# A change to a kernel

A Trainium2 kernel in raw Bass. Each change is traced through the code before it is run; then its result is given, and at the end why.

## The inputs

From the reference program:

~~~python
D_MODEL = 1024
BATCH = 1
SEQ = 256
DEPTH = 2
DEC_BATCH = 8
DEC_SEQ = 4
PAST_LEN = 256
PAGE_SIZE = 128
N_HEADS = 8
HEAD_DIM = D_MODEL // N_HEADS
IDX_HEADS = 8
IDX_DIM = 64
IDX_TOPK = 256
IDX_QBLOCK = 64
ATTN_SCALE = HEAD_DIM ** -0.5
ATTN_SPLITS = (N_HEADS * HEAD_DIM,
               2 * N_HEADS * HEAD_DIM,
               3 * N_HEADS * HEAD_DIM,
               3 * N_HEADS * HEAD_DIM + IDX_HEADS * IDX_DIM,
               3 * N_HEADS * HEAD_DIM + IDX_HEADS * IDX_DIM + IDX_DIM)
ATTN_IN = 3 * N_HEADS * HEAD_DIM + IDX_HEADS * IDX_DIM + IDX_DIM + IDX_HEADS
GM_CHUNK = 128
GM_WIDTH = D_MODEL
GM_GROUPS = 8
GM_GROUP_DIM = GM_WIDTH // GM_GROUPS
D_FF = 2816
N_EXPERTS = 8
TOP_K_EXPERTS = 2
D_FF_EXPERT = 3584
N_ATTN_LAYERS = (DEPTH + 1) // 2
N_GMLP_LAYERS = DEPTH // 2
EPS = 1e-6
NEG = -1e30
kernel_name = 'dsa_gmlp_hybrid_step'
~~~

The reference program's inputs, by name, type and shape:

~~~text
x_prompt: float32 [1, 256, 1024]
x_sample: float32 [8, 4, 1024]
cache_k: float32 [1, 20, 128, 8, 128]
cache_v: float32 [1, 20, 128, 8, 128]
cache_kidx: float32 [1, 20, 128, 64]
page_table: int32 [8, 2]
norm_mix: float32 [2, 1024]
norm_ffn: float32 [2, 1024]
attn_w_in: float32 [1, 1024, 3656]
attn_g_q: float32 [1, 128]
attn_g_k: float32 [1, 128]
attn_g_kidx: float32 [1, 64]
attn_w_out: float32 [1, 1024, 1024]
gm_w_in: float32 [1, 1024, 2048]
gm_ln_g: float32 [1, 1024]
gm_ln_b: float32 [1, 1024]
gm_w_s: float32 [1, 8, 128, 128]
gm_b_s: float32 [1, 8, 128]
gm_w_out: float32 [1, 1024, 1024]
ffn_w_gate: float32 [1, 1024, 2816]
ffn_w_up: float32 [1, 1024, 2816]
ffn_w_down: float32 [1, 2816, 1024]
moe_w_router: float32 [1, 1024, 8]
moe_w_gate: float32 [1, 8, 1024, 3584]
moe_w_up: float32 [1, 8, 1024, 3584]
moe_w_down: float32 [1, 8, 3584, 1024]
~~~

## The kernel

This version passes the check below. Parts that the changes do not touch are left out, as marked.

~~~python
# ... lines 1 to 3 stand in the diff
from concourse.alu_op_type import AluOpType as ALU
F32 = mybir.dt.float32
F32R = mybir.dt.float32r
I32 = mybir.dt.int32
ACT = mybir.ActivationFunctionType
AX = mybir.AxisListType
P = 128
D = 1024
KD = D // P
NP = 256
NSEQ, TS = 8, 4
NS = NSEQ * TS
T = NP + NS
ROWS = [P, P, NS]
H, HD = 8, 128
IH, ID = 8, 64
PAST = 256
PAGES = PAST // P
WS = PAST + TS
# ... lines 23 to 25 left out
E = 8
CH = 512
NCH = DFE // CH
SLOT = KD * CH
RING = 7
EPS = 1e-6
NEG = -1e30
MARK = -3e38
MARKED = -2e38
# ... lines 35 to 39 left out
WRING = 4
# ... lines 41 to 53 left out
class Bank:
# ... lines 55 to 57 left out
    def add(self, name, consumer):
        self.index[name] = len(self.order)
        self.order.append(consumer)
    def ap(self, name):
        return self.banks[self.index[name] % len(self.banks)]
    def full(self, name):
        return self.full_sem, self.index[name] + 1
    def freed(self, name):
        n = self.index[name]
        who = self.order[n]
        return self.freed_sem[who], self.order[:n + 1].count(who)
    def free_sem(self, name):
        return self.freed_sem[self.order[self.index[name]]]
    def room(self, engine, name):
        n = self.index[name] - len(self.banks)
        if n >= 0:
            who = self.order[n]
            engine.wait_ge(self.freed_sem[who], self.order[:n + 1].count(who))
def build(nc, a, out):
    ctx = ExitStack()
    def sem(name):
        return ctx.enter_context(nc.semaphore(name))
    def sb(name, shape, dt=F32, stack=None):
        return (stack or ctx).enter_context(nc.sbuf_tensor(name, shape, dt))
    def both(name, shape, stack=None):
# ... lines 83 to 89 stand in the diff
    iota = sb("iota", [P, P])
    epst = sb("epst", [P, 1])
    trunk = ExitStack()
    xT = sb("xT", [P, KD, T], stack=trunk)
    hT, hT_r = both("hT", [P, KD, T], trunk)
    bmask = sb("bmask", [NS, NSEQ], stack=trunk)
    rep4 = sb("rep4", [TS, NS], stack=trunk)
    gT = sb("gT", [P, 35], stack=trunk)
    rt = sb("rt", [P, T], stack=trunk)
    early = ExitStack()
    under = ExitStack()
    hE, hE_r = both("hE", [P, KD, T], under)
    under.close()
    tok = sb("tok", [P, 3, D], stack=early)
    vmask3 = sb("vmask3", [NS, TS, NSEQ], stack=early)
    vmask = sb("vmask", [NS, TS], stack=early)
    selm = sb("selm", [P, 2, NS], stack=early)
    rep32 = sb("rep32", [NS, P], stack=early)
    rep8 = sb("rep8", [IH, P], stack=early)
    small = sb("small", [35, P], stack=early)
    wi = sb("wi", [P, 2, IH], stack=early)
    wiT = sb("wiT", [IH, NS], stack=early)
    selw = sb("selw", [P, 2, NS], stack=early)
    kiT = sb("kiT", [P, T], stack=early)
    kitok = sb("kitok", [P, 3, ID], stack=early)
    sc0 = sb("sc0", [P, P], stack=early)
    sc1 = sb("sc1", [P, NP], stack=early)
    scs = sb("scs", [NS, WS], stack=early)
    m8 = sb("m8", [P, 8], stack=early)
    madd_s = sb("madd_s", [NS, PAST + NS], stack=early)
    madd_t = sb("madd_t", [NS, TS], stack=early)
    maddr = sb("maddr", [P, PAST + NS], stack=early)
# ... lines 122 to 140 stand in the diff
    rt2 = sb("rt2", [P, 2, T], stack=early)
    qkv = ExitStack()
    wde = sb("wde", [P, WRING, 1024], F32R, stack=qkv)
    qkv.close()
    KT = sb("KT", [P, 2, H, P], stack=early)
# ... lines 146 to 148 left out
    pt_i = sb("pt_i", [1, NSEQ * PAGES], I32, stack=early)
# ... lines 150 to 205 left out
    a_full, a_act, a_dve = sem("a_full"), sem("a_act"), sem("a_dve")
    b_full, b_act, b_dve = sem("b_full"), sem("b_act"), sem("b_dve")
    A = Bank(banks[0:6], a_full, {"act": a_act, "dve": a_dve})
    B = Bank(banks[6:8], b_full, {"act": b_act, "dve": b_dve})
    w_in = [sem(f"w_in{i}") for i in range(RING)]
    x_in = [sem(f"x_in{i}") for i in range(3)]
    par_in, pt_in, kip_in, gm_in, wr_in, ws_in = (sem(n) for n in
# ... lines 213 to 219 stand in the diff
    kt_free, part_used = sem("kt_free"), sem("part_used")
    stored = sem("stored")
    ln_ok, lnroot, ws_ok, wsS_ok = (sem(n) for n in ("ln_ok", "lnroot", "ws_ok", "wsS_ok"))
    mk_ok, mix_ok, ln_bad = (sem(n) for n in ("mk_ok", "mix_ok", "ln_bad"))
    moe_zero, neg_m1, ex_ok, sel_ok, items_ok = (sem(n) for n in ("moe_zero", "neg_m1", "ex_ok", "sel_ok", "items_ok"))
    d_head, d_tail, p_tail, d_used = (sem(n) for n in ("d_head", "d_tail", "p_tail", "d_used"))
    h_head, h_tail, hh_head, hh_tail = (sem(n) for n in ("h_head", "h_tail", "hh_head", "hh_tail"))
    q_head, q_tail, q_used = sem("q_head"), sem("q_tail"), sem("q_used")
    t_full, pg_full, ga_full, sc_full = (sem(n) for n in ("t_full", "pg_full", "ga_full", "sc_full"))
    heTh_ok, xgh_ok, hoh_ok, yh_ok = (sem(n) for n in ("heTh_ok", "xgh_ok", "hoh_ok", "yh_ok"))
    sg_ok, he_ok, heT_ok, xg_ok, pickT_ok, y_ok, pick_ok, sc_ok = (sem(n) for n in
        ("sg_ok", "he_ok", "heT_ok", "xg_ok", "pickT_ok", "y_ok", "pick_ok", "sc_ok"))
    NU = 6
    unit_tile = [0, 0, 1, 1, 1, 1]
# ... lines 234 to 259 stand in the diff
            A.add(("v", m, half), "act")
    for m in range(3):
        for half in range(2):
            A.add(("kt", m, half), "act")
    B.add("st", "act")
    B.add("stn", "act")
    NPG = NSEQ * PAGES
# ... lines 267 to 336 left out
        last = min(4 * i + 3, NFB - 1)
# ... lines 338 to 352 left out
    def w3(name, n=CH, k=KD, ring=ring):
        return ring[slot[name]][:, 0:k * n].rearrange("p (k f) -> p k f", k=k)
# ... lines 355 to 370 left out
    VQ0 = first_of["v", 0]
    FD0, GV0, GU0, GO0 = (first_of[t] for t in (("fd", 0, 0), ("gv", 0), ("gu", 0), ("go", 0)))
    def in_tile(n, ring=ring):
# ... lines 374 to 377 left out
        return w3(tile, width, ring=ring)[:, :, P * q:P * q + P]
# ... lines 379 to 390 left out
    def half_of(g, h, ring=ring):
# ... lines 392 to 406 left out
    x_prompt, x_sample = a["x_prompt"][0], a["x_sample"].rearrange("b t d -> (b t) d")
    n_pool = a["cache_k"].shape[1]
# ... lines 409 to 415 left out
    o_ki = (out["kidx_prompt"][0].rearrange("n s d -> (n s) d"),
# ... lines 417 to 419 left out
    def rows_of(pair, m):
        return pair[0][P * m:P * m + P, :] if m < 2 else pair[1]
    block = ctx.enter_context(nc.Block())
    @block.sync
    def _(sp):
        sp.dma_start(pt_i[0:1, :], a["page_table"].rearrange("(o b) n -> o (b n)", o=1)).then_inc(pt_in, 16)
# ... lines 426 to 439 stand in the diff
            elif name == "kiwi":
                t = tile_cols(s, SMALLW)
                sp.dma_start(t[:, :, 0:ID], cols(w_att, KI0, ID)).then_inc(got, 16)
                sp.dma_start(t[:, :, ID:2 * ID], cols(w_att, KI0, ID)).then_inc(got, 16)
                sp.dma_start(t[:, :, 2 * ID:SMALLW], cols(w_att, WI0, IH)).then_inc(got, 16)
            elif name[0] in ("q", "k", "v"):
# ... lines 446 to 454 stand in the diff
                    sp.dma_start(ring[s][:, D * j:D * j + D], src).then_inc(got, 16)
            elif name[0] == "wo":
                sp.dma_start(tile_cols(s, CH), cols(w_o, CH * name[1], CH)).then_inc(got, 16)
            elif name[0] in ("fg", "fu"):
                w = w_fg if name[0] == "fg" else w_fu
                width = min(CH, DFF - CH * name[1])
                sp.dma_start(tile_cols(s, width), cols(w, CH * name[1], width)).then_inc(got, 16)
            elif name[0] == "fd":
                _, half, part = name
                k = min(8, NFB - 8 * part)
                src = w_fd[1024 * part:1024 * part + P * k, CH * half:CH * half + CH]
                sp.dma_start(ring[s][:, 0:k * CH].rearrange("p (k f) -> p k f", k=k),
                             src.rearrange("(k p) f -> p k f", p=P)).then_inc(got, 16)
            elif name[0] in ("gv", "gu"):
                c0 = (D if name[0] == "gv" else 0) + CH * name[1]
                sp.dma_start(tile_cols(s, CH), cols(w_gi, c0, CH)).then_inc(got, 16)
            elif name[0] == "go":
                sp.dma_start(tile_cols(s, CH), cols(w_go, CH * name[1], CH)).then_inc(got, 16)
        def expert_tile(e, g, kind, c):
            s, got = expert_slot(g), w_in[expert_slot(g)]
            if kind != DOWN:
                w = a["moe_w_gate" if kind == GATE else "moe_w_up"][0]
                src = w[bass.ds(e, 1), :, CH * c:CH * c + CH].rearrange("o (k p) f -> p (o k) f", p=P)
                sp.dma_start(tile_cols(s, CH), src).then_inc(got, 16)
# ... lines 479 to 483 left out
        for g, (kind, c) in enumerate(PRO + BODY):
            if g < RING:
                sp.wait_ge(*stream[N0 + g - RING][1])
            else:
                sp.wait_ge(q_used, U0 + 2 * (g - RING + 1))
            expert_tile(c // NCH, g, kind, c % NCH)
        sp.wait_ge(items_ok, 1)
# ... lines 491 to 500 left out
    def _(pool):
        done = [0]
        def link(ins):
            done[0] += 1
            ins.then_inc(pchain, 1)
            pool.wait_ge(pchain, done[0])
# ... lines 507 to 514 left out
        select(ident[:], ALU.not_equal, 1.0, 0, [[-1, P]], 1).then_inc(const, 1)
# ... lines 516 to 526 left out
        select(rep4[:].rearrange("k (b t) -> k b t", t=TS), ALU.not_equal, 1.0, 0, [[0, NSEQ], [-1, TS]], 1)
        select(upper[:], ALU.is_ge, 0.0, -1, [[1, P]], -1)
        select(bmask[:], ALU.is_ge, 0.0, 0, [[-TS, NSEQ]], 1)
        link(select(vmask3[:], ALU.is_ge, 0.0, 0, [[-1, TS], [-TS, NSEQ]], 1))
        select(bmask[:], ALU.is_ge, 0.0, TS - 1, [[TS, NSEQ]], -1)
        select(vmask3[:], ALU.is_ge, 0.0, TS - 1, [[0, TS], [TS, NSEQ]], -1)
# ... lines 533 to 556 stand in the diff
        select(sc1[:], ALU.is_ge, NEG, P, [[-1, NP]], 1).then_inc(masked, 1)
        pool.wait_ge(*A.freed(("wst", 1)))
        select(wsT[:], ALU.is_ge, 0.0, 0, [[0, 8], [1, P]], -1).then_inc(ws_ok, 1)
        pool.wait_ge(*A.freed(("go", KD - 1)))
# ... lines 561 to 564 left out
    def _(act):
        nonlocal N_STORED
        done = [0]
        def link(ins):
            done[0] += 1
            ins.then_inc(achain, 1)
            act.wait_ge(achain, done[0])
        def copy(dst, src):
            return nc.scalar.activation(dst, src, ACT.Copy)
        def store(dst, src):
            nonlocal N_STORED
            N_STORED += 1
            act.dma_start(dst, src).then_inc(stored, 16)
        split = [0]
        def heads_before(stop):
            while split[0] < stop:
                n = split[0]
                act.wait_ge(*arrived_at[quarters[n][0]])
                ahead, first = (WRING, 0) if n < F0 else (WD, F0)
                if n >= first + ahead:
                    act.wait_ge(d_used, n - ahead + 1)
                copy(its_heads(n), in_tile(n)).then_inc(d_head, 1)
                split[0] += 1
        def h_heads(ready, seen, src=hL):
            for c in range(KD):
                act.wait_ge(ready, seen + c + 1)
                copy(hT_r[:, c, :], src[:, c, :]).then_inc(h_head, 1)
        start_counters(act, pickT_ok)
        act.dma_start(tok[:, 0, :], x_prompt[0:P, :]).then_inc(x_in[0], 16)
        for r, w in enumerate((a["norm_mix"][0], a["norm_ffn"][0], a["norm_mix"][1], a["norm_ffn"][1])):
            act.dma_start(small[8 * r:8 * r + 8, :], w.rearrange("(c p) -> c p", p=P)).then_inc(par_in, 16)
        act.dma_start(small[32:33, :], a["attn_g_q"]).then_inc(par_in, 16)
# ... lines 597 to 621 stand in the diff
                h, r = 2 * p + j, slice(ID * j, ID * j + ID)
# ... lines 623 to 660 stand in the diff
                act.wait_ge(*B.full(("qkn", j)))
                if j >= 2:
# ... lines 663 to 668 stand in the diff
            for m in range(3):
                r = ROWS[m]
                copy(tok[0:r, m, CH * half:CH * half + CH], A.ap(("v", m, half))[0:r, :]).then_inc(a_act, 1)
        act.wait_ge(*A.freed(("v", 2, 1)))
        for m in range(3):
            store(rows_of(o_v, m), tok[0:ROWS[m], m, :])
        for m in range(3):
            for half in range(2):
                act.wait_ge(*A.full(("kt", m, half)))
                r = ROWS[m]
                copy(ktok[0:r, m, CH * half:CH * half + CH], A.ap(("kt", m, half))[0:r, :]).then_inc(a_act, 1)
# ... lines 680 to 689 left out
        def take_kt(n):
# ... lines 691 to 693 left out
            copy(KT[:, n % 2, 0:4, :], A.ap(("ktr", n, 0))[:].rearrange("p (h s) -> p h s", h=4)).then_inc(a_act, 1)
        take_kt(0)
        for b in range(NSEQ):
# ... lines 697 to 699 left out
            if 1 <= b <= NU:
# ... lines 701 to 704 left out
                copy(PT[:, u % 2, :], A.ap(("pt", u))[:]).then_inc(a_act, 1)
# ... lines 706 to 783 left out
        for m in range(3):
            act.wait_ge(neg_m1, m + 1)
            nc.scalar.activation(ex[0:ROWS[m], m, :], lg[0:ROWS[m], m, 0:E], ACT.Exp,
                                 bias=cden[0:ROWS[m], m, 0:1]).then_inc(ex_ok, 1)
# ... lines 788 to 853 left out
    def _(dve):
        v = nc.vector
        done = [0]
        def link(ins):
            done[0] += 1
            ins.then_inc(chain, 1)
            dve.wait_ge(chain, done[0])
# ... lines 861 to 868 left out
        def h_tail_of(c):
            turned[0] += 1
            dve.wait_ge(h_head, turned[0])
            v.tensor_tensor(hL_r[:, c, :], hL[:, c, :], hT_r[:, c, :].bitcast(F32), ALU.subtract).then_inc(h_tail, 1)
        def norm(n, xt_ready, dst=None):
            if xt_ready:
                dve.wait_ge(*xt_ready)
            v.tensor_tensor(hT[:, 4:8, :], xT[:, 4:8, :], xT[:, 4:8, :], ALU.mult).then_inc(sq_dve, 1)
            dve.wait_ge(*B.freed(("ssq", n)))
            link(v.reciprocal(rt[:], rt[:]))
            for c in range(KD):
                v.scalar_tensor_tensor(out=(hT if dst is None else dst)[:, c, :], in0=xT[:, c, :],
                                       scalar=gT[:, 8 * n + c:8 * n + c + 1],
                                       in1=rt[:], op0=ALU.mult, op1=ALU.mult).then_inc(h_ready, 1)
                if dst is hL and c >= 1:
                    h_tail_of(c - 1)
            if dst is hL:
                h_tail_of(KD - 1)
# ... lines 887 to 900 stand in the diff
                h, r = 2 * p + j, slice(ID * j, ID * j + ID)
# ... lines 902 to 943 stand in the diff
                link(v.max(m8[0:NS, :], scs[:]))
                if last:
                    link(v.memset(m8[0:NS, 1:8], MARK))
                link(v.match_replace(scs[:], m8[0:NS, :], scs[:], MARK))
                yield
            dve.wait_ge(masked, 1)
            for scx in (sc0, sc1):
                for r in range(TOPK_P // 8):
                    link(v.max(m8[:], scx[:]))
                    link(v.match_replace(scx[:], m8[:], scx[:], MARK))
                    yield
            v.tensor_scalar(sc0[:], sc0[:], MARKED, NEG, ALU.is_gt, ALU.mult).then_inc(smask_ok, 1)
            v.tensor_scalar(sc1[:], sc1[:], MARKED, NEG, ALU.is_gt, ALU.mult).then_inc(smask_ok, 1)
            link(v.tensor_scalar(scs[:], scs[:], MARKED, NEG, ALU.is_gt, ALU.mult))
            link(v.tensor_tensor(scs[:, PAST:WS], scs[:, PAST:WS], madd_t[:], ALU.min))
            v.tensor_copy(madd_s[:, 0:PAST], scs[:, 0:PAST])
            link(v.tensor_scalar(scs[:, PAST:WS], scs[:, PAST:WS], NEG, None, ALU.subtract))
            own = madd_s[:, PAST:PAST + NS].rearrange("p (b t) -> p b t", t=TS)
            link(v.tensor_tensor(own, scs[:, PAST:WS].unsqueeze(1).broadcast_to([NS, NSEQ, TS]),
# ... lines 963 to 978 stand in the diff
                next(choosing, None)
        for _ in choosing:
            pass
        def softmax_in(u, rows, nh, w, bank, mask):
            half = sm[0:rows, u % 2, 0:nh * w].rearrange("p (h w) -> p h w", h=nh)
            if u >= 2:
                dve.wait_ge(*A.full(("pt", u - 2) if u - 2 < NU else ("spt", u - 2 - NU)))
            v.tensor_tensor(half, bank[0:rows, 0:nh * w].rearrange("p (h w) -> p h w", h=nh),
                            mask.unsqueeze(1).broadcast_to([rows, nh, w]), ALU.add).then_inc(a_dve, 1)
# ... lines 988 to 993 left out
        def softmax_out(u, rows, nh, w, half):
            dve.wait_ge(exp_ok, u + 1)
            link(v.reciprocal(st[0:rows, 2 * (u % 2) + 1, 4:4 + nh], st[0:rows, 2 * (u % 2) + 1, 0:nh]))
            v.tensor_tensor(half, half, st[0:rows, 2 * (u % 2) + 1, 4:4 + nh].unsqueeze(2).broadcast_to([rows, nh, w]),
                            ALU.mult).then_inc(p_ok, 1)
        def take_kt(n):
# ... lines 1000 to 1002 left out
            v.tensor_copy(KT[:, n % 2, 4:8, :], A.ap(("ktr", n, 1))[:].rearrange("p (h s) -> p h s", h=4))\
             .then_inc(a_dve, 1)
# ... lines 1005 to 1056 left out
        for m in range(3):
# ... lines 1058 to 1064 left out
            ins = v.bn_aggr(mv[0:r, m, 0:2], bn[0:r, m, :])
# ... lines 1066 to 1107 left out
        v.tensor_copy(lg[:, 0:2, 0:E], A.ap("rt")[:, 0:2 * E].rearrange("p (m e) -> p m e", m=2))
        v.tensor_copy(lg[0:NS, 2, 0:E], A.ap("rt")[0:NS, 2 * E:3 * E]).then_inc(a_dve, 1)
        dve.wait_ge(*A.freed("rt"))
        for m in range(3):
# ... lines 1112 to 1116 left out
            ins = v.tensor_scalar(sel[0:r, m, :], wk[0:r, m, 0:E], MARKED, None, ALU.is_lt)
# ... lines 1118 to 1218 left out
    def _(pe):
        mm = nc.tensor.matmul
        tr = nc.tensor.transpose
        def weights(name):
            pe.wait_ge(*arrived_at[name])
        def ssq(n):
            B.room(pe, ("ssq", n))
            pe.wait_ge(sq_act, n + 1)
            pe.wait_ge(sq_dve, n + 1)
            for c in range(KD):
                last = mm(B.ap(("ssq", n))[:, 0:T], ones[:], hT[:, c, :], start=(c == 0), stop=(c == KD - 1))
            last.then_inc(b_full, 1)
        def project(group, tile, col, ready, rhs=hT, k=KD, width=P, ncols=T):
            A.room(pe, group)
            for c in range(k):
                if ready is not None:
                    pe.wait_ge(ready[0], ready[1] + c)
                last = mm(A.ap(group)[0:width, 0:ncols], tile[:, c, col:col + width], rhs[:, c, 0:ncols],
                          start=(c == 0), stop=(c == k - 1))
            last.then_inc(a_full, 1)
# ... lines 1239 to 1244 left out
        def project_split(group, n, tails, ready=None):
# ... lines 1246 to 1254 left out
            last.then_inc(a_full, 1)
        def to_tokens(group, src, m, half, ready):
# ... lines 1257 to 1261 left out
            last.then_inc(a_full, 1)
        def project_tokens_split(name, half, n0, tails, seen=None):
            for m in range(3):
                A.room(pe, (name, m, half))
            for q in range(QU):
                pe.wait_ge(*its_tails_ready(n0 + q))
                if seen is not None:
                    pe.wait_ge(h_tail, seen + 2 * q + 2)
                w_h, w_l = its_heads(n0 + q), in_tile(n0 + q, ring_r)
                for m in range(3):
# ... lines 1272 to 1277 left out
                    if q == QU - 1:
                        last.then_inc(a_full, 1)
                read.then_inc(d_used, 1)
        start_counters(pe, q_used)
        pe.wait_ge(const, 1)
        pe.wait_ge(par_in, 16 * 8)
        tr(A.ap("par")[:, 0:35], small[:], ident[0:35, 0:35]).then_inc(a_full, 1)
        for m in range(3):
            pe.wait_ge(x_in[m], 16)
        for c in range(KD):
            A.room(pe, ("xt", c))
            for m in range(3):
# ... lines 1290 to 1299 stand in the diff
        A.room(pe, "wi")
        for m in range(2):
            for c in range(KD):
                mm(A.ap("wi")[:, IH * m:IH * m + IH], hE[:, c, P * m:P * m + P], kw[:, c, 2 * ID:SMALLW],
                   start=(c == 0), stop=(c == KD - 1))
        for c in range(KD):
            last = mm(A.ap("wi")[0:IH, 64:64 + NS], kw[:, c, 2 * ID:SMALLW], hE[:, c, NP:T],
# ... lines 1307 to 1318 stand in the diff
            for j in range(4):
# ... lines 1320 to 1358 stand in the diff
            mm(B.ap(("qkn", n))[:, 0:T], ones[:], sq2[:, n % 2, :], start=True, stop=True).then_inc(b_full, 1)
        for n in range(16):
# ... lines 1361 to 1366 stand in the diff
        for m in range(3):
            for half in range(2):
                to_tokens(("kt", m, half), kT, m, half, A.freed(("qk", 15)))
        def keys_turn(n):
            weights(("kp", n // 4))
            page = ring[slot[("kp", n // 4)]][:, D * (n % 4):D * (n % 4) + D]
            for q in range(2):
# ... lines 1374 to 1377 left out
                last.then_inc(a_full, 1)
        def keys_dot(n):
            b, pg = n // 2, n % 2
# ... lines 1381 to 1386 left out
            if n == NPG - 1:
                last.then_inc(b_full, 1)
# ... lines 1389 to 1393 left out
        for b in range(NSEQ):
            if b < NU:
# ... lines 1396 to 1400 left out
                last.then_inc(a_full, 1)
# ... lines 1402 to 1661 left out
def kernel(**inputs):
# ... lines 1663 to 1666 left out
    arrays, ins, outs = {}, {}, {}
    for name in INS:
        x = np.ascontiguousarray(inputs[name])
        arrays[f"in_{name}"] = x
        ins[name] = nc.dram_tensor(f"in_{name}", x.shape, mybir.dt.from_np(x.dtype), kind="ExternalInput").ap()
    for name, shape in OUTS.items():
        outs[name] = nc.dram_tensor(f"out_{name}", shape, F32, kind="ExternalOutput").ap()
# ... lines 1674 to 1677 left out
~~~

## The check

Each version is built for the chip and then run in the instruction-level simulator with its race detector on. The run must end, and the outputs must be finite and agree with the reference within bounds. A version can fail by a data race, a semaphore race, a deadlock, NaN or inf, wrong values, a read of memory that it has not written, or a refusal by the build. The simulator fills memory that was never written with NaN and refuses most reads of bytes that still belong to an earlier tile. The race detector takes semaphore waits and drains, with what follows from them, as order. Queue order serves between TensorE's matmuls and transposes, except in the row-tile case below; on another engine it does not order a compute instruction's write after an earlier compute instruction's read, whatever the distance. It also counts as data races, when nothing orders them, two engines on one PSUM bank and 32-partition quadrant, reads included; two matmuls from different row tiles of one tiling mode into one bank and quadrant; and two Pool instructions in which different Q7 cores both read or both write the same 16 partitions, the cores being counted from each operand's start partition. A wait on an engine's compute instruction covers its earlier compute instructions. Most reads of SBUF or PSUM bytes last written under another tensor's name are refused, padding included.

## Change 1, to the kernel above

~~~diff
--- before.py
+++ after.py
@@ -1,3 +1,4 @@
+import itertools
 from contextlib import ExitStack
 import concourse.bass as bass
 from concourse import mybir
@@ -83,7 +84,19 @@
         with ExitStack() as under:
             bits12 = sb(name + "_r", shape, F32R, stack=under)
         return sb(name, shape, stack=stack), bits12
-    ring, ring_r = zip(*(both(f"ring{i}", [P, SLOT]) for i in range(RING)))
+    rings = [both(f"ring{i}", [P, SLOT]) for i in range(RING - 2)]
+    idx = ExitStack()
+    qiz = sb("qiz", [P, IH, T], stack=idx)
+    qix = sb("qix", [P, NSEQ, IH, TS], stack=idx)
+    kipT = sb("kipT", [P, NSEQ * PAGES, P], stack=idx)
+    kip = sb("kip", [P, NSEQ * PAGES, 2, ID], stack=idx)
+    kisq = sb("kisq", [P, T], stack=idx)
+    rls = sb("rls", [P, 2, WS], stack=idx)
+    selm4 = sb("selm4", [P, 2, NS, IH], stack=idx)
+    idx.close()
+    assert IH * T + NSEQ * NS + 2 * NSEQ * PAGES * P + T + 2 * WS + 2 * NS * IH <= 2 * SLOT
+    rings += [both(f"ring{i}", [P, SLOT]) for i in range(RING - 2, RING)]
+    ring, ring_r = zip(*rings)
     ident = sb("ident", [P, P])
     ones = sb("ones", [P, P])
     upper = sb("upper", [P, P])
@@ -122,19 +135,11 @@
     big = sb("big", [P, 6 * CH], stack=early)
     rl = big[:].rearrange("p (g c) -> p g c", g=6)
     ktok = big[:].rearrange("p (m c) -> p m c", m=3)
+    kieps = big[:, KD * T:KD * T + T]
+    hN = big[:, 0:KD * T].rearrange("p (k t) -> p k t", k=KD)
     stS = big[:, 0:CH]
     stN = big[0:NS, CH:CH + H * NS]
     sPT = big[:, 2 * CH:2 * CH + 6 * P].rearrange("p (g c) -> p g c", g=2)
-    idx = ExitStack()
-    qiz = sb("qiz", [P, IH, T], stack=idx)
-    qix = sb("qix", [P, NSEQ, IH, TS], stack=idx)
-    kip = sb("kip", [P, NSEQ * PAGES, 2, ID], stack=idx)
-    kipT = sb("kipT", [P, NSEQ * PAGES, P], stack=idx)
-    kip0 = sb("kip0", [P, NSEQ * PAGES, ID], stack=idx)
-    kisq = sb("kisq", [P, T], stack=idx)
-    rls = sb("rls", [P, 2, WS], stack=idx)
-    selm4 = sb("selm4", [P, 2, NS, IH], stack=idx)
-    idx.close()
     qT = sb("qT", [P, H, T], stack=early)
     kT = sb("kT", [P, H, T], stack=early)
     sq2 = sb("sq2", [P, 2, T], stack=early)
@@ -213,7 +218,8 @@
         ("par_in", "pt_in", "kip_in", "gm_in", "wr_in", "ws_in"))
     const, zeros, chain, achain, pchain = (sem(n) for n in ("const", "zeros", "chain", "achain", "pchain"))
     sq_act, sq_dve, root, h_ready = (sem(n) for n in ("sq_act", "sq_dve", "root", "h_ready"))
-    par_ok, kisq_ok, kiroot, kiT_ok, kip2_ok = (sem(n) for n in ("par_ok", "kisq_ok", "kiroot", "kiT_ok", "kip2_ok"))
+    par_ok, kisq_ok, kiroot, kiT_ok, kip2_ok, kieps_ok = (sem(n) for n in ("par_ok", "kisq_ok", "kiroot", "kiT_ok", "kip2_ok", "kieps_ok"))
+    hg_ready = sem("hg_ready")
     score_ok, masked, smask_ok, selw_ok = (sem(n) for n in ("score_ok", "masked", "smask_ok", "selw_ok"))
     qsq, qroot, qk_ok = (sem(n) for n in ("qsq", "qroot", "qk_ok"))
     neg_ok, exp_ok, p_ok = (sem(n) for n in ("neg_ok", "exp_ok", "p_ok"))
@@ -234,26 +240,29 @@
     unit_heads = [range(0, 4), range(4, 8), range(0, 2), range(2, 4), range(4, 6), range(6, 8)]
     A.add("par", "dve")
     for c in range(KD):
-        A.add(("xt", c), "act" if c % 2 == 0 else "dve")
+        A.add(("xt", c), "dve")
     B.add(("ssq", 0), "act")
     for p in range(4):
         A.add(("qi", p), "act" if p % 2 == 0 else "dve")
     A.add("ki", "dve")
     A.add("wi", "dve")
     B.add("kissq", "act")
-    A.add("wrep", "dve")
     for q in range(4):
         A.add(("kipt", q), "act")
-    A.add("kio", "act")
-    for g in range(2):
-        A.add(("iss", g), "act")
-    A.add("isel", "dve")
-    for g in range(6):
-        A.add(("is", g), "act")
     for n in range(16):
         A.add(("qk", n), "dve")
         if n:
             B.add(("qkn", n - 1), "act")
+        if n == 0:
+            A.add("wrep", "dve")
+            A.add("kio", "act")
+            for g in range(2):
+                A.add(("iss", g), "act")
+        elif n < 4:
+            if n == 1:
+                A.add("isel", "dve")
+            for g in range(2 * n - 2, 2 * n):
+                A.add(("is", g), "act")
     B.add(("qkn", 15), "act")
     for half in range(2):
         for m in range(3):
@@ -426,14 +435,21 @@
         for m in range(1, 3):
             src = x_prompt[P * m:P * m + P, :] if m < 2 else x_sample
             sp.dma_start(tok[0:ROWS[m], m, :], src).then_inc(x_in[m], 16)
-        pages = None
         for n, (name, _) in enumerate(stream):
             if n >= RING:
                 sp.wait_ge(*stream[n - RING][1])
             if n == 1:
                 sp.wait_ge(par_in, 16 * 8)
             if n == 3:
-                sp.wait_ge(kip_in, 16 * NSEQ * PAGES)
+                sp.wait_ge(pt_in, 16)
+                for j in range(NSEQ * PAGES):
+                    pg = sp.value_load(pt_i[0:1, j:j + 1], min_val=0, max_val=n_pool - 1)
+                    sp.dma_start(kip[:, j, 0, :], a["cache_kidx"][0][bass.ds(pg, 1), :, :].rearrange("o s d -> (o s) d"))\
+                      .then_inc(kip_in, 16)
+            if n == RING - 2:
+                sp.wait_ge(*A.full(("is", 5)))
+                sp.wait_ge(*A.freed("wrep"))
+                sp.wait_ge(*A.freed("isel"))
             s, got = n % RING, w_in[n % RING]
             if name == "qi":
                 sp.dma_start(tile_cols(s, CH), cols(w_att, QI0, CH)).then_inc(got, 16)
@@ -446,9 +462,6 @@
                 c0 = {"q": Q0, "k": K0, "v": V0}[name[0]] + CH * name[1]
                 sp.dma_start(tile_cols(s, CH), cols(w_att, c0, CH)).then_inc(got, 16)
             elif name[0] in ("kp", "vp"):
-                if pages is None:
-                    sp.wait_ge(pt_in, 16)
-                    pages = True
                 for j in range(2 * PAGES):
                     pg = sp.value_load(pt_i[0:1, 4 * name[1] + j:4 * name[1] + j + 1], min_val=0, max_val=n_pool - 1)
                     src = cache[name[0]][bass.ds(pg, 1), :, :].rearrange("o s c -> (o s) c")
@@ -533,24 +546,17 @@
         nc.gpsimd.iota(iota[:], [[1, P]], base=0, channel_multiplier=0,
                        allow_small_or_imprecise_dtypes=True).then_inc(const, 1)
         pool.wait_ge(kip_in, 16 * NSEQ * PAGES)
-        for j in range(2):
-            last = nc.gpsimd.tensor_copy(kip[:, :, j, :], kip0[:, :, :])
-        last.then_inc(kip2_ok, 1)
+        nc.gpsimd.tensor_copy(kip[:, :, 1, :], kip[:, :, 0, :]).then_inc(kip2_ok, 1)
         def tail_of(n):
             pool.wait_ge(d_head, n + 1)
             nc.gpsimd.tensor_tensor(in_tile(n, ring_r), in_tile(n), its_heads(n).bitcast(F32), ALU.subtract)\
               .then_inc(p_tail, 1)
-        pool.wait_ge(*A.full("wi"))
-        for c in range(KD):
-            pool.wait_ge(h_head, c + 1)
-            nc.gpsimd.tensor_tensor(hE_r[:, c, :], hE[:, c, :], hT_r[:, c, :].bitcast(F32), ALU.subtract)\
-              .then_inc(h_tail, 1)
-        for n in range(7):
+        for n in range(13):
             tail_of(n)
         pool.wait_ge(score_ok, 2)
         select(sc0[:], ALU.is_ge, NEG, 0, [[-1, P]], 1)
         select(sc1[:], ALU.is_ge, NEG, P, [[-1, NP]], 1).then_inc(masked, 1)
-        for n in range(7, VQ0):
+        for n in range(13, VQ0):
             tail_of(n)
         pool.wait_ge(smask_ok, 2)
         select(sc0[:], ALU.is_ge, NEG, 0, [[-1, P]], 1)
@@ -597,25 +603,18 @@
         act.dma_start(small[33:34, :], a["attn_g_k"]).then_inc(par_in, 16)
         act.dma_start(small[34:35, 0:ID], a["attn_g_kidx"]).then_inc(par_in, 16)
         act.dma_start(small[34:35, ID:P], a["attn_g_kidx"]).then_inc(par_in, 16)
-        act.wait_ge(pt_in, 16)
-        for j in range(NSEQ * PAGES):
-            pg = act.value_load(pt_i[0:1, j:j + 1], min_val=0, max_val=n_pool - 1)
-            act.dma_start(kip0[:, j, :], a["cache_kidx"][0][bass.ds(pg, 1), :, :].rearrange("o s d -> (o s) d"))\
-               .then_inc(kip_in, 16)
         def squares_and_root(n, xt_ready):
             act.wait_ge(*xt_ready)
             nc.scalar.activation(hT[:, 0:4, :], xT[:, 0:4, :], ACT.Square).then_inc(sq_act, 1)
             act.wait_ge(*B.full(("ssq", n)))
             nc.scalar.activation(rt[:], B.ap(("ssq", n))[:, 0:T], ACT.Sqrt, bias=epst[:, 0:1], scale=1.0 / D)\
               .then_inc(b_act, 1)
-        for c in range(0, KD, 2):
-            act.wait_ge(*A.full(("xt", c)))
-            copy(xT[:, c, :], A.ap(("xt", c))[:, 0:T]).then_inc(a_act, 1)
-        act.wait_ge(const, 1)
-        act.wait_ge(*A.freed(("xt", KD - 2)))
-        squares_and_root(0, A.freed(("xt", KD - 1)))
+        act.wait_ge(*A.freed(("xt", 3)))
+        nc.scalar.activation(hT[:, 0:4, :], xT[:, 0:4, :], ACT.Square)
+        act.wait_ge(*A.freed(("xt", KD - 1)))
+        nc.scalar.activation(hT[:, 4:8, :], xT[:, 4:8, :], ACT.Square).then_inc(sq_act, 1)
         act.wait_ge(zeros, 1)
-        for p in (0, 2):
+        def take_qi(p):
             act.wait_ge(*A.full(("qi", p)))
             bank = A.ap(("qi", p))
             for j in range(2):
@@ -623,38 +622,45 @@
                 copy(qiz[r, h, :], bank[r, 0:T])
                 last = copy(qix[r, :, h, :], bank[r, NP:T].rearrange("p (b t) -> p b t", t=TS))
             last.then_inc(a_act, 1)
+        take_qi(0)
+        act.wait_ge(*B.full(("ssq", 0)))
+        nc.scalar.activation(rt[:], B.ap(("ssq", 0))[:, 0:T], ACT.Sqrt, bias=epst[:, 0:1], scale=1.0 / D)\
+          .then_inc(b_act, 1)
+        take_qi(2)
+        act.wait_ge(sq_dve, 1)
+        h_heads(h_ready, 0, hN)
+        heads_before(2)
         act.wait_ge(*A.full("ki"))
         nc.scalar.activation(kisq[:], A.ap("ki")[:, 0:T], ACT.Square).then_inc(kisq_ok, 1)
         act.wait_ge(*B.full("kissq"))
-        act.wait_ge(h_ready, KD)
-        nc.scalar.activation(rt[:], B.ap("kissq")[:, 0:T], ACT.Sqrt, bias=epst[:, 0:1], scale=1.0 / P)\
-          .then_inc(b_act, 1)
+        nc.scalar.activation(rt[:], B.ap("kissq")[:, 0:T], ACT.Sqrt, scale=1.0 / P).then_inc(b_act, 1)
+        heads_before(3)
         for q in range(4):
             act.wait_ge(*A.full(("kipt", q)))
             copy(kipT[:, 4 * q:4 * q + 4, :], A.ap(("kipt", q))[:].rearrange("p (a s) -> p a s", a=4)).then_inc(a_act, 1)
-        act.wait_ge(*A.full("kio"))
-        kio = A.ap("kio")[:, 0:3 * P].rearrange("p (m d) -> p m d", m=3)
-        copy(kitok[:, 0:2, :], kio[:, 0:2, 0:ID])
-        copy(kitok[0:NS, 2, :], kio[0:NS, 2, 0:ID]).then_inc(a_act, 1)
-        act.wait_ge(*A.freed("kio"))
-        for m in range(3):
-            store(rows_of(o_ki, m), kitok[0:ROWS[m], m, :])
-        for g in range(2):
-            act.wait_ge(*A.full(("iss", g)))
-            nc.scalar.activation(rls[:, g, :], A.ap(("iss", g))[:, 0:WS], ACT.Relu, scale=ID ** -0.5).then_inc(a_act, 1)
-        h_heads(h_ready, 0, hE)
-        act.wait_ge(*A.full("isel"))
-        for g in range(6):
-            if g < WRING:
-                heads_before(g + 1)
-            act.wait_ge(*A.full(("is", g)))
-            nc.scalar.activation(rl[:, g, :], A.ap(("is", g))[:], ACT.Relu, scale=ID ** -0.5).then_inc(a_act, 1)
+        def take_indexer(n):
+            if n == 0:
+                act.wait_ge(*A.full("kio"))
+                kio = A.ap("kio")[:, 0:3 * P].rearrange("p (m d) -> p m d", m=3)
+                copy(kitok[:, 0:2, :], kio[:, 0:2, 0:ID])
+                copy(kitok[0:NS, 2, :], kio[0:NS, 2, 0:ID]).then_inc(a_act, 1)
+                for g in range(2):
+                    act.wait_ge(*A.full(("iss", g)))
+                    nc.scalar.activation(rls[:, g, :], A.ap(("iss", g))[:, 0:WS], ACT.Relu, scale=ID ** -0.5)\
+                      .then_inc(a_act, 1)
+            else:
+                act.wait_ge(h_tail, KD)
+                for g in range(2 * n - 2, 2 * n):
+                    act.wait_ge(*A.full(("is", g)))
+                    nc.scalar.activation(rl[:, g, :], A.ap(("is", g))[:], ACT.Relu, scale=ID ** -0.5).then_inc(a_act, 1)
         for n in range(17):
             if n < 16:
                 act.wait_ge(*A.full(("qk", n)))
                 if n >= 2:
                     act.wait_ge(*B.full(("qkn", n - 2)))
                 nc.scalar.activation(sq2[:, n % 2, :], A.ap(("qk", n))[:, 0:T], ACT.Square).then_inc(qsq, 1)
+                if n < 4:
+                    take_indexer(n)
                 heads_before(n + 1 + WRING)
             if n >= 1:
                 j = n - 1
@@ -663,6 +669,10 @@
                     act.wait_ge(*A.freed(("qk", j - 2)))
                 nc.scalar.activation(rt2[:, j % 2, :], B.ap(("qkn", j))[:, 0:T], ACT.Sqrt, bias=epst[:, 0:1],
                                      scale=1.0 / HD).then_inc(b_act, 1)
+            if n == 4:
+                act.wait_ge(*A.freed("kio"))
+                for m in range(3):
+                    store(rows_of(o_ki, m), kitok[0:ROWS[m], m, :])
         heads_before(F0)
         act.wait_ge(*A.full(("v", 2, 1)))
         for half in range(2):
@@ -887,14 +897,22 @@
         start_counters(dve, sc_ok, y_ok)
         dve.wait_ge(*A.full("par"))
         v.tensor_copy(gT[:], A.ap("par")[:, 0:35]).then_inc(a_dve, 1)
-        for c in range(1, KD, 2):
+        for c in range(KD):
             dve.wait_ge(*A.full(("xt", c)))
+            if c == 0:
+                dve.wait_ge(*A.freed("par"))
+            v.tensor_scalar(hE[:, c, :], A.ap(("xt", c))[:, 0:T], gT[:, c:c + 1], None, ALU.mult).then_inc(hg_ready, 1)
             v.tensor_copy(xT[:, c, :], A.ap(("xt", c))[:, 0:T]).then_inc(a_dve, 1)
-        dve.wait_ge(*A.freed(("xt", KD - 1)))
-        dve.wait_ge(*A.full(("xt", KD - 1)))
-        norm(0, A.freed(("xt", KD - 2)), hE)
+        dve.wait_ge(const, 2)
+        link(v.tensor_reduce(selm[:], selm4[:], AX.X, ALU.add))
+        link(v.tensor_reduce(vmask[:], vmask3[:], AX.X, ALU.add))
+        link(v.tensor_scalar(madd_t[:], vmask[:], 1.0, -NEG, ALU.subtract, ALU.mult))
+        dve.wait_ge(sq_act, 1)
+        link(v.tensor_tensor(hT[:, 0:4, :], hT[:, 0:4, :], hT[:, 4:8, :], ALU.add))
+        link(v.tensor_tensor(hT[:, 0:2, :], hT[:, 0:2, :], hT[:, 2:4, :], ALU.add))
+        v.tensor_tensor(hT[:, 0, :], hT[:, 0, :], hT[:, 1, :], ALU.add).then_inc(sq_dve, 1)
         dve.wait_ge(zeros, 1)
-        for p in (1, 3):
+        def take_qi(p):
             dve.wait_ge(*A.full(("qi", p)))
             bank = A.ap(("qi", p))
             for j in range(2):
@@ -902,42 +920,58 @@
                 v.tensor_copy(qiz[r, h, :], bank[r, 0:T])
                 last = v.tensor_copy(qix[r, :, h, :], bank[r, NP:T].rearrange("p (b t) -> p b t", t=TS))
             last.then_inc(a_dve, 1)
+        take_qi(1)
+        dve.wait_ge(*B.freed(("ssq", 0)))
+        v.scalar_tensor_tensor(out=kieps[:], in0=rt[:], scalar=EPS * P, in1=rt[:], op0=ALU.mult, op1=ALU.mult)\
+         .then_inc(kieps_ok, 1)
+        dve.wait_ge(kieps_ok, 1)
+        link(v.reciprocal(rt[:], rt[:]))
+        for c in range(KD):
+            v.tensor_tensor(hN[:, c, :], hE[:, c, :], rt[:], ALU.mult).then_inc(h_ready, 1)
+        take_qi(3)
         dve.wait_ge(*B.freed("kissq"))
         link(v.reciprocal(rt[:], rt[:]))
         v.scalar_tensor_tensor(out=kiT[:], in0=A.ap("ki")[:, 0:T], scalar=gT[:, 34:35], in1=rt[:],
                                op0=ALU.mult, op1=ALU.mult).then_inc(a_dve, 1)
         dve.wait_ge(*A.full("wi"))
+        for c in range(KD):
+            dve.wait_ge(h_head, c + 1)
+            v.tensor_tensor(hE_r[:, c, :], hN[:, c, :], hT_r[:, c, :].bitcast(F32), ALU.subtract).then_inc(h_tail, 1)
         v.tensor_scalar(wi[:], A.ap("wi")[:, 0:2 * IH].rearrange("p (m h) -> p m h", m=2), IH ** -0.5, None, ALU.mult)
         v.tensor_scalar(wiT[:], A.ap("wi")[0:IH, 64:64 + NS], IH ** -0.5, None, ALU.mult).then_inc(a_dve, 1)
-        dve.wait_ge(const, 2)
-        link(v.tensor_reduce(selm[:], selm4[:], AX.X, ALU.add))
-        link(v.tensor_reduce(vmask[:], vmask3[:], AX.X, ALU.add))
-        dve.wait_ge(*A.full("wrep"))
-        v.tensor_tensor(selw[:, 0, :], selm[:, 0, :], A.ap("wrep")[:, 0:NS], ALU.mult)
-        v.tensor_tensor(selw[:, 1, :], selm[:, 1, :], A.ap("wrep")[:, 0:NS], ALU.mult).then_inc(a_dve, 1)
-        dve.wait_ge(*A.full("isel"))
-        v.tensor_copy(scs[:], A.ap("isel")[0:NS, 0:WS]).then_inc(a_dve, 1)
-        dve.wait_ge(*A.freed("isel"))
-        link(v.tensor_tensor(scs[:, PAST:WS], scs[:, PAST:WS], vmask[:], ALU.mult))
-        link(v.tensor_scalar(madd_t[:], vmask[:], 1.0, -NEG, ALU.subtract, ALU.mult))
-        link(v.tensor_tensor(scs[:, PAST:WS], scs[:, PAST:WS], madd_t[:], ALU.add))
-        for i, scx in ((0, sc0), (1, sc1)):
-            w = P * (i + 1)
-            per = CH // w
-            for h in range(IH):
-                g, j = (h // per, h % per) if i == 0 else (2 + h // per, h % per)
-                if j == 0:
-                    dve.wait_ge(*A.freed(("is", g)))
-                src = rl[:, g, w * j:w * j + w]
-                if h == 0:
-                    ins = v.tensor_scalar(scx[:], src, wi[:, i, h:h + 1], None, ALU.mult)
-                else:
-                    ins = v.scalar_tensor_tensor(out=scx[:], in0=src, scalar=wi[:, i, h:h + 1], in1=scx[:],
-                                                 op0=ALU.mult, op1=ALU.add)
-                if h == IH - 1:
-                    ins.then_inc(score_ok, 1)
-                else:
-                    link(ins)
+        dve.wait_ge(*A.freed("wi"))
+        def take_indexer(n):
+            if n == 0:
+                dve.wait_ge(*A.full("wrep"))
+                v.tensor_tensor(selw[:, 0, :], selm[:, 0, :], A.ap("wrep")[:, 0:NS], ALU.mult)
+                v.tensor_tensor(selw[:, 1, :], selm[:, 1, :], A.ap("wrep")[:, 0:NS], ALU.mult).then_inc(a_dve, 1)
+            elif n == 1:
+                dve.wait_ge(*A.full("isel"))
+                v.tensor_copy(scs[:], A.ap("isel")[0:NS, 0:WS]).then_inc(a_dve, 1)
+                dve.wait_ge(*A.freed("isel"))
+                link(v.tensor_tensor(scs[:, PAST:WS], scs[:, PAST:WS], vmask[:], ALU.mult))
+                link(v.tensor_tensor(scs[:, PAST:WS], scs[:, PAST:WS], madd_t[:], ALU.add))
+        def scores():
+            for i, scx in ((0, sc0), (1, sc1)):
+                w = P * (i + 1)
+                per = CH // w
+                for h in range(IH):
+                    g, j = (h // per, h % per) if i == 0 else (2 + h // per, h % per)
+                    if j == 0:
+                        dve.wait_ge(*A.freed(("is", g)))
+                    src = rl[:, g, w * j:w * j + w]
+                    if h == 0:
+                        ins = v.tensor_scalar(scx[:], src, wi[:, i, h:h + 1], None, ALU.mult)
+                    else:
+                        ins = v.scalar_tensor_tensor(out=scx[:], in0=src, scalar=wi[:, i, h:h + 1], in1=scx[:],
+                                                     op0=ALU.mult, op1=ALU.add)
+                    if h == IH - 1:
+                        ins.then_inc(score_ok, 1)
+                        dve.wait_ge(score_ok, i + 1)
+                    else:
+                        link(ins)
+                    if h % 2:
+                        yield
         def rounds():
             for r in range(TOPK_S // 8 + 1):
                 last = r == TOPK_S // 8
@@ -963,16 +997,20 @@
                                  bmask[:].unsqueeze(2).broadcast_to([NS, NSEQ, TS]), ALU.mult))
             v.tensor_scalar(madd_s[:, PAST:PAST + NS], madd_s[:, PAST:PAST + NS], NEG, None, ALU.add).then_inc(mk_ok, 1)
             yield
-        choosing = rounds()
+        choosing = itertools.chain(scores(), rounds())
+        take_indexer(0)
         for n in range(16):
             dve.wait_ge(*B.freed(("qkn", n)))
             link(v.reciprocal(rt2[:, n % 2, :], rt2[:, n % 2, :]))
             dst, g = (qT, 32) if n < 8 else (kT, 33)
             v.scalar_tensor_tensor(out=dst[:, n % 8, :], in0=A.ap(("qk", n))[:, 0:T], scalar=gT[:, g:g + 1],
                                    in1=rt2[:, n % 2, :], op0=ALU.mult, op1=ALU.mult).then_inc(a_dve, 1)
+            if n == 0:
+                take_indexer(1)
             if n + WRING >= VQ0:
                 tails_before(n + 1 + WRING)
-            next(choosing, None)
+            if n >= 3:
+                next(choosing, None)
         for n in range(VQ0 + WRING, F0):
             tails_before(n + 1)
             for _ in range(3):
@@ -1290,10 +1328,13 @@
                 r = ROWS[m]
                 last = tr(A.ap(("xt", c))[:, P * m:P * m + r], tok[0:r, m, P * c:P * c + P], ident[0:r, 0:r])
             last.then_inc(a_full, 1)
-        ssq(0)
         weights("qi")
         for p in range(4):
-            project(("qi", p), w3("qi"), P * p, (h_ready, 1) if p == 0 else None, hE)
+            project(("qi", p), w3("qi"), P * p, (hg_ready, 1) if p == 0 else None, hE)
+            if p == 1:
+                B.room(pe, ("ssq", 0))
+                pe.wait_ge(sq_dve, 1)
+                mm(B.ap(("ssq", 0))[:, 0:T], ones[:], hT[:, 0, :], start=True, stop=True).then_inc(b_full, 1)
         weights("kiwi")
         kw = w3("kiwi", SMALLW)
         project("ki", kw, 0, None, hE)
@@ -1307,12 +1348,10 @@
                       start=(c == 0), stop=(c == KD - 1))
         last.then_inc(a_full, 1)
         B.room(pe, "kissq")
+        pe.wait_ge(kieps_ok, 1)
+        mm(B.ap("kissq")[:, 0:T], ident[:], kieps[:], start=True, stop=False)
         pe.wait_ge(kisq_ok, 1)
-        mm(B.ap("kissq")[:, 0:T], ones[:], kisq[:], start=True, stop=True).then_inc(b_full, 1)
-        A.room(pe, "wrep")
-        pe.wait_ge(*A.freed("wi"))
-        pe.wait_ge(const, 2)
-        mm(A.ap("wrep")[:, 0:NS], rep8[:], wiT[:], start=True, stop=True).then_inc(a_full, 1)
+        mm(B.ap("kissq")[:, 0:T], ones[:], kisq[:], start=False, stop=True).then_inc(b_full, 1)
         pe.wait_ge(kip2_ok, 1)
         for q in range(4):
             A.room(pe, ("kipt", q))
@@ -1320,39 +1359,48 @@
                 last = tr(A.ap(("kipt", q))[:, P * j:P * j + P],
                           kip[:, 4 * q + j, :, :].rearrange("p a d -> p (a d)"), ident[:])
             last.then_inc(a_full, 1)
-        A.room(pe, "kio")
-        pe.wait_ge(*A.freed("ki"))
-        for m in range(3):
-            last = tr(A.ap("kio")[0:ROWS[m], P * m:P * m + P], kiT[:, P * m:P * m + ROWS[m]], ident[:])
-        last.then_inc(a_full, 1)
-        pe.wait_ge(*A.freed(("qi", 2)))
-        pe.wait_ge(*A.freed(("qi", 3)))
-        for g in range(2):
-            A.room(pe, ("iss", g))
-            for j in range(4):
-                b = 4 * g + j
-                rows = A.ap(("iss", g))[NS * j:NS * j + NS, :]
-                q = qix[:, b, :, :].rearrange("p h t -> p (h t)")
-                pe.wait_ge(*A.freed(("kipt", b // 2)))
-                mm(rows[:, 0:PAST], q, kipT[:, 2 * b:2 * b + 2, :].rearrange("p a s -> p (a s)"), start=True, stop=True)
-                last = mm(rows[:, PAST:WS], q, kiT[:, NP + TS * b:NP + TS * b + TS], start=True, stop=True)
-            last.then_inc(a_full, 1)
-        A.room(pe, "isel")
-        pe.wait_ge(*A.freed("wrep"))
-        for g in range(2):
-            pe.wait_ge(*A.freed(("iss", g)))
-            last = mm(A.ap("isel")[0:NS, 0:WS], selw[:, g, :], rls[:, g, :], start=(g == 0), stop=(g == 1))
-        last.then_inc(a_full, 1)
-        for g in range(6):
-            A.room(pe, ("is", g))
-            i = 0 if g < 2 else 1
-            w = P * (i + 1)
-            per = CH // w
-            for j in range(per):
-                h = (g if i == 0 else g - 2) * per + j
-                last = mm(A.ap(("is", g))[:, w * j:w * j + w], qiz[:, h, P * i:P * i + P], kiT[:, 0:w],
-                          start=True, stop=True)
-            last.then_inc(a_full, 1)
+        def indexer(n):
+            if n == 0:
+                A.room(pe, "wrep")
+                pe.wait_ge(*A.freed("wi"))
+                pe.wait_ge(const, 2)
+                mm(A.ap("wrep")[:, 0:NS], rep8[:], wiT[:], start=True, stop=True).then_inc(a_full, 1)
+                A.room(pe, "kio")
+                pe.wait_ge(*A.freed("ki"))
+                for m in range(3):
+                    last = tr(A.ap("kio")[0:ROWS[m], P * m:P * m + P], kiT[:, P * m:P * m + ROWS[m]], ident[:])
+                last.then_inc(a_full, 1)
+                pe.wait_ge(*A.freed(("qi", 2)))
+                pe.wait_ge(*A.freed(("qi", 3)))
+                for g in range(2):
+                    A.room(pe, ("iss", g))
+                    for j in range(4):
+                        b = 4 * g + j
+                        rows = A.ap(("iss", g))[NS * j:NS * j + NS, :]
+                        q = qix[:, b, :, :].rearrange("p h t -> p (h t)")
+                        pe.wait_ge(*A.freed(("kipt", b // 2)))
+                        mm(rows[:, 0:PAST], q, kipT[:, 2 * b:2 * b + 2, :].rearrange("p a s -> p (a s)"),
+                           start=True, stop=True)
+                        last = mm(rows[:, PAST:WS], q, kiT[:, NP + TS * b:NP + TS * b + TS], start=True, stop=True)
+                    last.then_inc(a_full, 1)
+                return
+            if n == 1:
+                A.room(pe, "isel")
+                pe.wait_ge(*A.freed("wrep"))
+                for g in range(2):
+                    pe.wait_ge(*A.freed(("iss", g)))
+                    last = mm(A.ap("isel")[0:NS, 0:WS], selw[:, g, :], rls[:, g, :], start=(g == 0), stop=(g == 1))
+                last.then_inc(a_full, 1)
+            for g in range(2 * n - 2, 2 * n):
+                A.room(pe, ("is", g))
+                i = 0 if g < 2 else 1
+                w = P * (i + 1)
+                per = CH // w
+                for j in range(per):
+                    h = (g if i == 0 else g - 2) * per + j
+                    last = mm(A.ap(("is", g))[:, w * j:w * j + w], qiz[:, h, P * i:P * i + P], kiT[:, 0:w],
+                              start=True, stop=True)
+                last.then_inc(a_full, 1)
         def head_ssq(n):
             B.room(pe, ("qkn", n))
             pe.wait_ge(qsq, n + 1)
@@ -1361,6 +1409,8 @@
             project_split(("qk", n), n, hE_r, 1 if n == 0 else None)
             if n:
                 head_ssq(n - 1)
+            if n < 4:
+                indexer(n)
         head_ssq(15)
         for half in range(2):
             project_tokens_split("v", half, VQ0 + QU * half, hE_r)
~~~

### Trace

1. Hunks in order.
   - `itertools` import.
   - Rings 0 to 4 are made first; `qiz`, `qix`, `kipT`, `kip`, `kisq`, `rls`, `selm4` move under rings 5 and 6.
   - `kieps` and `hN` become views of `big`; `kip0` goes.
   - New semaphores `kieps_ok`, `hg_ready`.
   - Bank A order: all `xt` go to dve; `wrep`, `kio`, `iss`, `isel`, `is` are interleaved with `qk` 0 to 3.
   - SP: the `kip` loads sit before stream entry 3; entry 5 waits for the indexer.
   - Pool: one `kip` copy; h tails removed; tail loops split at 13.
   - ACT: squares, `take_qi`, h heads from `hN`, `take_indexer` inside the qk loop.
   - DVE: `hE` = xT times gain, square sums, `hN`, h tails, `take_indexer`, `scores()` generator.
   - PE: `qi` 0 and 1 before the ssq matmul, two-part `kissq`, `indexer(n)` after each of the first four `project_split`.

2. Space and names under rings 5 and 6. The elements are IH*T = 2304, qix 256, kipT 2048, kip 2048, kisq 288, rls 520, selm4 512, in all 7976, against 2*SLOT = 8192. The assert's terms give 2304 + 256 + 4096 + 288 + 520 + 512 = 7976, the same total. Are the bytes overwritten too early? SP at n == 5 waits `A.full(("is", 5))`, `A.freed("wrep")` and `A.freed("isel")`. The `is` matmuls are the last readers of `qiz`, so the idea holds if those waits can be met.

3. `big` views. `hN` takes columns 0 to 2303 and `kieps` 2304 to 2591, within 3072. Does ACT overwrite `hN` through `rl` while DVE reads it? `act.wait_ge(h_tail, KD)` precedes the first `rl` write, and the tails are the last DVE readers of `hN`. Closed there.

4. `rt` and `hT`. ACT writes `rt` for `kissq` after `h_heads(h_ready, 0, hN)`, which waited h_ready up to 8, so DVE's reads of the first root have finished. `kieps_ok` orders the read of `rt` before the in-place reciprocal. `hT_r` is written by ACT after `B.full(("ssq", 0))`, so the ones matmul has read `hT[:, 0, :]`. These close.

5. `hE` to `hE_r`. DVE writes `hE_r` after `A.full("wi")`, and PE's reads of `hE` (qi, ki, wi) come before that increment in its queue. DVE's own read of `hE` for `hN` is covered by h_ready, then ACT's h_head. Closed. The removed `act.wait_ge(const, 1)` is replaced through `zeros` and through PE's `const` wait behind `B.full(("ssq", 0))`; where `epst` is written is left out.

6. `kissq`. The `ident` matmul has start=True, the `ones` matmul start=False, both into one bank from TensorE; the Trainium skill says the first matmul clears the written bits and the next one adds. The bank is B index 1 of two, with no room wait. Fine.

7. Bank A numbering with six banks. par 0; xt 1 to 8; qi 9 to 12; ki 13; wi 14; kipt 15 to 18; ("qk", 0) 19; wrep 20; kio 21; iss 22, 23; ("qk", 1) 24; isel 25; is 0, 1 at 26, 27; ("qk", 2) 28.

8. DVE-consumed entries in that order: par 1, xt up to 9, qi 1 and 3 up to 11, ki 12, wi 13, ("qk", 0) 14, wrep 15, ("qk", 1) 16, isel 17. So `A.freed("wrep")` means a_dve >= 15, and `A.freed(("qk", 0))` means 14.

9. What does DVE really increment? par 1, xt 9, qi 1 makes 10, qi 3 makes 11, kiT makes 12, wiT makes 13. Then `take_indexer(0)` runs before `for n in range(16)`, and its `selw[:, 1, :]` write gives 14. The qk 0 write would give 15. DVE consumes wrep before qk 0, the reverse of the list. The count for wrep is therefore reached only once qk 0 is also freed.

10. Can DVE free qk 0? At n = 0 it first does `dve.wait_ge(*B.freed(("qkn", 0)))`. B order is ssq 0, kissq, qkn 0, all act, so this is b_act >= 3. The first two increments are the ssq and kissq roots. The third is ACT's Sqrt for j = 0, in the loop trip n = 1.

11. ACT's trip n = 0: waits ("qk", 0), squares, then `take_indexer(0)` needs kio and iss, which PE's `indexer(0)` gives; rooms there are wi, kipt 0, 1 and 2, all freed. `heads_before(5)` waits d_used 1, given by `project_split` 0. No stop here. Trip n = 1: waits ("qk", 1), squares, then `if n < 4: take_indexer(n)`, which waits `A.full(("is", 0))`, a_full >= 27. Only after that does the code reach `j = n - 1` and the Sqrt that raises b_act to 3.

12. PE for n = 1: project 1, whose room is kipt 3; `head_ssq(0)` waits qsq 1 and goes through; then `indexer(1)`. `A.room(pe, "isel")` is 25 - 6 = 19, qk 0, a_dve >= 14, already met by wrep's increment. Next comes `pe.wait_ge(*A.freed("wrep"))`, a_dve >= 15. The value stands at 14. The `is` matmuls that raise a_full to 27 come after this wait in the same queue.

13. Is there another source for the fifteenth a_dve increment? The DVE code between `take_indexer(0)` and the qk 0 write has only the wait, a linked reciprocal and the `.then_inc(a_dve, 1)`. Pool, ACT and SP do not touch a_dve in the printed lines. Had the counts matched, the room of isel would have asked for qk 0 freed as well, so the circle stands with either numbering.

14. The circle: PE waits a_dve 15 from DVE's qk 0; DVE waits b_act 3 from ACT's root in trip 1; ACT waits a_full 27 from PE's `is` 0. SP at entry 5 waits on `is` 5 and is stuck behind it. Entries 2 and 3, which qk 0 and 1 and the heads use, are reached before that, so nothing stops the run sooner.

15. Remaining places. `scores()` needs `is` and comes later. The h-tail move to DVE waits on h_head before each trip, which closes. The Pool copy of `kip` reads what kip_in covers.

16. Weighing: the early SBUF moves close, so no earlier fault appears in the printed lines. The three-engine circle depends on no timing and is expected to be met on every schedule as a hang in the first qk trips.

Verdict before the run: it deadlocks (chance of passing: 3 in 100).

### Result

The version failed with a data race.

~~~text
RaceCondition: Single-core race (core 0)
WRITE(hE) without proper synchronization with prior op READ(tok) which is PE instruction #5, but this WRITE is only synchronized with PE instructions through #4.
Prior Instruction I-4478 :  PE Matmult out=[dt.float32@bank2_set:[[512, 128], [1, 128]]] in=[dt.float32@ident_set:[[128, 128], [1, 128]], dt.float32@tok_set+128:[[3072, 128], [1, 128]]] start_tensor_calc=True stop_tensor_calc=True is_transpose=True tile_size=(128, 128) tile_position=(0, 0) 
Current Instruction I-2734 : DVE TensorScalarPtr wait:S[a_dve]>=1 out=[dt.float32@hE_set:[[2304, 128], [1, 288]]] in=[dt.float32@bank1_set:[[512, 128], [1, 288]], dt.float32@gT_set:[[35, 128], [1, 1]]] op0=AluOpType.mult reverse0=False op1=AluOpType.bypass reverse1=False apply_transpose=False is_tensor_scalar_addr=False is_scalar_tensor_tensor=False is_tensor_tensor_scan=False negate_second_output=False  update:S[hg_ready]++1
~~~

## Trying a fix

`hE` is placed under `tok`, in its first 2304 of 3072 columns. PE #1 is the par transpose, #2 to #4 fill xt 0, and #5 reads `tok` from column 128 for xt 1. DVE's wait for xt 0 covers only #4, yet the changed loop already writes `hE[:, 0, :]`. Every `hE` write must follow the last xt transpose. The loop should therefore only fill `xT`, which lets PE reuse banks, and scale from `xT` afterwards. Behind this stands the circle of steps 9 to 14: it opens if ACT takes the root before the indexer's banks. DVE also frees wrep before qk 0, the reverse of the list. The same slip holds for isel: it precedes qk 1 on DVE, giving 16 where `A.freed("isel")` asks 17. Moving both into list order mends the counts.

~~~diff
--- before.py
+++ after.py
@@ -660,6 +660,4 @@
                     act.wait_ge(*B.full(("qkn", n - 2)))
                 nc.scalar.activation(sq2[:, n % 2, :], A.ap(("qk", n))[:, 0:T], ACT.Square).then_inc(qsq, 1)
-                if n < 4:
-                    take_indexer(n)
                 heads_before(n + 1 + WRING)
             if n >= 1:
@@ -670,4 +668,6 @@
                 nc.scalar.activation(rt2[:, j % 2, :], B.ap(("qkn", j))[:, 0:T], ACT.Sqrt, bias=epst[:, 0:1],
                                      scale=1.0 / HD).then_inc(b_act, 1)
+            if n < 4:
+                take_indexer(n)
             if n == 4:
                 act.wait_ge(*A.freed("kio"))
@@ -900,8 +900,8 @@
         for c in range(KD):
             dve.wait_ge(*A.full(("xt", c)))
-            if c == 0:
-                dve.wait_ge(*A.freed("par"))
-            v.tensor_scalar(hE[:, c, :], A.ap(("xt", c))[:, 0:T], gT[:, c:c + 1], None, ALU.mult).then_inc(hg_ready, 1)
             v.tensor_copy(xT[:, c, :], A.ap(("xt", c))[:, 0:T]).then_inc(a_dve, 1)
+        dve.wait_ge(*A.freed(("xt", KD - 1)))
+        for c in range(KD):
+            v.tensor_scalar(hE[:, c, :], xT[:, c, :], gT[:, c:c + 1], None, ALU.mult).then_inc(hg_ready, 1)
         dve.wait_ge(const, 2)
         link(v.tensor_reduce(selm[:], selm4[:], AX.X, ALU.add))
@@ -999,5 +999,4 @@
             yield
         choosing = itertools.chain(scores(), rounds())
-        take_indexer(0)
         for n in range(16):
             dve.wait_ge(*B.freed(("qkn", n)))
@@ -1006,6 +1005,6 @@
             v.scalar_tensor_tensor(out=dst[:, n % 8, :], in0=A.ap(("qk", n))[:, 0:T], scalar=gT[:, g:g + 1],
                                    in1=rt2[:, n % 2, :], op0=ALU.mult, op1=ALU.mult).then_inc(a_dve, 1)
-            if n == 0:
-                take_indexer(1)
+            if n < 2:
+                take_indexer(n)
             if n + WRING >= VQ0:
                 tails_before(n + 1 + WRING)
~~~

The wait for xt 7 covers every `tok` transpose, and `A.freed(("xt", KD - 1))` covers the `xT` copies. DVE then increments a_dve in list order: qk 0 at 14, wrep 15, qk 1 16, isel 17. ACT's root 0 frees qk 0 before its wait on is 0, and root 1 comes before is 2 and 3, so PE can pass each room. The remaining risk lies in left-out placement, the `project_split` waits and the changed scaling; passing looks more likely than not. Chance of passing: 73 in 100.

The patched version passed the check.

The run confirms the patch as a whole; no run tested the reordering hunks alone, the hang was never shown by a run, and the patched version was not run on a chip. The patch cures the race: `hE` is now scaled from `xT` once every `xt` bank is copied. It gives up the overlap of gain scaling with the transposes. The try's "Every `hE` write must follow the last xt transpose" asks more than the bytes do. `hE[:, 0, :]` lies over columns 0 to 287 of `tok`, which only xt 0, 1 and 2 read; of the eight chunks only 3, 6 and 7 lie over columns that xt 7 reads. Storing `hE` apart from `tok` would be another place, if space allows.

## Why change 1 failed

Before the change, `hE` was first written in `norm(0, ..., hE)`, after `A.full(("xt", KD - 1))`, hence after every transpose.

The rule comes from the message, and the Trainium skill agrees: engines run in parallel and unsynchronised access to one memory is a hazard. On a chip PE could transpose gain-scaled values instead of input, depending on timing (not run).

For the banks, `freed` turns the list order of a consumer's own entries into a count. Where that consumer frees them in another order, the wait stands for other instructions than meant: it can pass too early, or ask for one that comes later.

The trace in hindsight. Step 5 went wrong. It tested `hE` only against `hE_r`, PE's projections and DVE's own read for `hN`, and took for granted that `hE`'s bytes were free when the new `v.tensor_scalar(hE[:, c, :], ...)` runs. No step asked who else owns them, though `under.close()` stands directly before `tok`. Step 1 also misread the hunk: its "`hE` = xT times gain" is not what the line does, for it scales `A.ap(("xt", c))` inside the transpose loop, before the `xT` copy. The removed `dve.wait_ge(*A.full(("xt", KD - 1)))` was the line to list; only the removed `const` wait was. Step 2 did the overlay check for the rings alone, and step 16's "early SBUF moves close" is therefore false.

The circle of steps 8 to 14 holds on recount. It lies later than the first `hE` write, so it was ranked wrongly as first; that hang was not run. The end of step 14, "nothing stops the run sooner", and "no earlier fault appears in the printed lines" in step 16 are false, since the race stopped the run and its lines are printed. The trace also missed that DVE would wait on itself at isel. The patched version has neither stop, since it ran to the end.

To carry over. When a write to a buffer is moved earlier, find every tensor allocated over the same bytes (a stack closed before the next `sb`) and check that the new wait covers their last reads and writes on the bytes that the moved write touches, as the removed wait did.
